# A change to a kernel

A Trainium2 kernel in Tile for eight cores. Each change is traced through the code before it is run; then its result is given, and at the end why.

## The inputs

From the reference program:

~~~python
D_MODEL = 1024
BATCH = 1
SEQ = 1024
DEPTH = 1
PLE_DIM = 256
EPS = 1e-6
GMLP_WIDTH = 1024
GMLP_GROUPS = 4
GMLP_GROUP_DIM = GMLP_WIDTH // GMLP_GROUPS
GMLP_CHUNK = 128
HGRN_HEADS = 8
HGRN_KEY_DIM = 128
HGRN_VAL_DIM = 128
HGRN_FORGET_WIDTH = HGRN_HEADS * HGRN_KEY_DIM
HGRN_WIDTH = HGRN_HEADS * HGRN_VAL_DIM
HGRN_CHUNK = 32
COL_SIZES = (GMLP_WIDTH, GMLP_WIDTH, GMLP_WIDTH, HGRN_FORGET_WIDTH, HGRN_FORGET_WIDTH, HGRN_WIDTH, HGRN_WIDTH, D_MODEL, D_MODEL)
IN_COLS = sum(COL_SIZES)
SPLIT_POINTS = tuple(int(c) for c in np.cumsum(COL_SIZES)[:-1])
kernel_name = "hybrid_gmlp_hgrn2_gated_block"
_first_inputs = setup_float32
_narrow_inputs = setup_float32
~~~

The reference program's inputs, by name, type and shape, before any split over the cores:

~~~text
x: bfloat16 [1, 1024, 1024]
p: bfloat16 [1, 1, 1024, 256]
w_in: bfloat16 [1, 1024, 9216]
gmlp_ln_g: bfloat16 [1, 1024]
gmlp_ln_b: bfloat16 [1, 1024]
gmlp_w_s: bfloat16 [1, 4, 128, 128]
gmlp_b_s: bfloat16 [1, 4, 128]
hgrn_lb_logits: bfloat16 [2, 1024]
hgrn_norm_g: bfloat16 [1, 8, 128]
w_branch_a: bfloat16 [1, 1024, 1024]
w_branch_b: bfloat16 [1, 1024, 1024]
w_out: bfloat16 [1, 1024, 1024]
g_pre: bfloat16 [1, 1024]
g_post: bfloat16 [1, 1024]
w_ple: bfloat16 [1, 256, 1024]
w_ple_gate: bfloat16 [1, 1024, 1024]
b_ple_gate: bfloat16 [1, 1024]
g_ple: bfloat16 [1, 1024]
~~~

## The kernel

This version passes the check below.

~~~python
from concourse import mybir, bass
import concourse.tile as tile
from concourse.libnrt import get_dma_mask_from_physical, logical_to_physical_core_id, PhysicalAddress
BF = mybir.dt.bfloat16
F16 = mybir.dt.float16
F32 = mybir.dt.float32
ACT = mybir.ActivationFunctionType
OP = mybir.AluOpType
AX = ("core_a", "core_b", "hbm")
EPS = 1e-6
FLOOR = 1e-4
POOL = mybir.EngineType.Pool
def input_shard_spec():
    return {
        "x": (None, AX, None),
        "gmlp_ln_g": (None, AX),
        "gmlp_ln_b": (None, AX),
        "gmlp_w_s": (None, ("core_a", "core_b"), None, None),
        "gmlp_b_s": (None, ("core_a", "core_b"), None),
        "hgrn_lb_logits": (None, AX),
        "hgrn_norm_g": (None, AX, None),
    }
def kernel(tc, ins, outs):
    nc = tc.nc
    out = outs[0]
    G = [list(range(8))]
    V, S, P, T, Y = nc.vector, nc.scalar, nc.gpsimd, nc.tensor, nc.sync
    x = ins["x"][0]
    win = ins["w_in"][0].rearrange("(k p) c -> p k c", p=128)
    with (
        tc.sbuf_pool(name="sb", bufs=1) as sb,
        tc.sbuf_pool(name="wk", bufs=2) as wk,
        tc.psum_pool(name="psA", bufs=1) as psA,
        tc.psum_pool(name="psB", bufs=4) as psB,
        tc.psum_pool(name="psC", bufs=3) as psC,
    ):
        def st(shape, dt=BF, name=None, tag=None):
            return sb.tile(shape, dt, name=name, tag=tag or name)
        def wt(shape, dt, name, tag):
            return wk.tile(shape, dt, name=name, tag=tag)
        def pa(shape, dt, name):
            return psA.tile(shape, dt, name=name, tag="a")
        def pb(shape, dt, name):
            return psB.tile(shape, dt, name=name, tag="b")
        def pc(shape, dt, name):
            return psC.tile(shape, dt, name=name, tag="c")
        hT = st([128, 8, 8, 128], BF, "hT")
        r_st = st([128, 8, 16], F32, "r_st")
        r_g = [st([128, 8, 2, 64], F16, f"r_g{w}") for w in range(2)]
        r_ya = [st([128, 8, 64], BF, f"r_ya{w}") for w in range(2)]
        r_ob = [st([128, 8, 64], BF, f"r_ob{w}") for w in range(2)]
        xo = st([128, 1024], BF, "xo")
        r_out = st([128, 8, 1024], BF, "r_out")
        coll = tc.collective(
            replica_groups=G,
            shared_outs=[hT[:], r_st[:], r_g[0][:], r_g[1][:], r_ya[0][:], r_ya[1][:], r_ob[0][:], r_ob[1][:], xo[:], r_out[:]],
            sems=11,
        )
        with coll as cc, tc.manual_schedule():
            xm = st([128, 1024], BF, "xm")
            Y.dma_start(out=xm[:, 0:512], in_=x[:, 0:512])
            S.dma_start(out=xm[:, 512:1024], in_=x[:, 512:1024])
            w = {}
            S.preload_act_table_set("exp_and_others")
            def load_w(name, col, width=128):
                w[name] = st([128, 8, width], BF, "w_" + name)
                Y.dma_start(out=w[name][:], in_=win[:, :, bass.ds(spid * width + col * 1024, width)])
            def cload(shape, src, name, dt=BF, eng=Y):
                t = st(shape, dt, name)
                eng.dma_start(out=t[:], in_=src)
                return t
            gpr = cload([8, 128], ins["g_pre"][0].rearrange("(k p) -> k p", p=128), "gpr", eng=S)
            lbl = cload([128, 2], ins["hgrn_lb_logits"].rearrange("a p -> p a"), "lbl", eng=S)
            zz = st([128, 512], BF, "zz")
            V.memset(zz[:].bitcast(F32), 0.0)
            def warm(widths):
                for n in widths:
                    wps = pc([128, 512], F32, "warm")
                    T.matmul(wps[:, 0:n], zz[:, 0:128], zz[:, 0:n], start=True, stop=True)
            warm([512] * 7)
            nh = st([128, 8], F32, "nh")
            P.memset(nh[:], -0.5)
            ident = st([128, 128], BF, "ident")
            P.memset(ident[:], 1.0)
            P.affine_select(out=ident[:], in_=ident[:], pattern=[[-1, 128]], compare_op=OP.is_equal,
                            fill=0.0, base=0, channel_multiplier=1)
            msk = st([128, 128], BF, "msk")
            P.memset(msk[:], 1.0)
            P.affine_select(out=msk[:], in_=msk[:], pattern=[[1, 128]], compare_op=OP.is_ge,
                            fill=0.0, base=0, channel_multiplier=-1)
            P.memset(msk[0:64, 64:128], 0.0)
            tril = st([128, 128], BF, "tril")
            P.memset(tril[:], 1.0)
            P.affine_select(out=tril[:], in_=tril[:], pattern=[[-1, 128]], compare_op=OP.is_ge,
                            fill=0.0, base=0, channel_multiplier=1)
            def rsq(ap):
                P.tensor_tensor(ap, ap, nh[0:ap.shape[0], 0:ap.shape[-1]], OP.pow)
            ones = st([128, 128], BF, "ones")
            V.memset(ones[:], 1.0)
            onesd = st([128, 128], BF, "onesd")
            V.memset(onesd[:], 1.0 / 128.0)
            ones32 = st([128, 128], F32, "ones32")
            V.memset(ones32[:], 1.0)
            spid = nc.sync.partition_id()
            load_w("f", 4)
            load_w("inp", 5)
            ws = cload([128, 128], ins["gmlp_w_s"][0, 0], "ws")
            po = st([128, 256], BF, "po")
            for wv in range(2):
                Y.dma_start(out=po[wv * 64:(wv + 1) * 64, :], in_=ins["p"][0, 0, bass.ds(spid * 64 + wv * 512, 64), :])
            mine = st([128, 8, 128], BF, "mine")
            ssx = st([128, 6], F32, "ssx")
            junk = wt([128, 512], BF, "junk", "qt")
            junk2 = wt([128, 512], BF, "junk2", "za")
            tpg = pa([128, 8], BF, "tpg")
            T.transpose(tpg[:], gpr[:], ident[0:8, 0:8])
            warm([512] * 1)
            for n in range(2):
                c0 = n * 512
                S.activation(junk[:, n * 256:(n + 1) * 256], xm[:, c0:c0 + 256], ACT.Square, scale=1.0 / 32.0,
                             accum_out=ssx[:, n:n + 1])
                V.scalar_tensor_tensor(junk2[:, n * 256:(n + 1) * 256], xm[:, c0 + 256:c0 + 512], 1.0 / 1024.0,
                                       xm[:, c0 + 256:c0 + 512], OP.mult, OP.mult, accum_out=ssx[:, 2 + n:3 + n])
            V.scalar_tensor_tensor(ssx[:, 4:5], ssx[:, 0:1], EPS, ssx[:, 2:3], OP.add, OP.add)
            rx = st([128, 1], F32, "rx")
            V.scalar_tensor_tensor(rx[:], ssx[:, 1:2], ssx[:, 3:4], ssx[:, 4:5], OP.add, OP.add)
            rsq(rx[:])
            gpre = st([128, 8], F32, "gpre")
            V.tensor_copy(gpre[:], tpg[:])
            dgx = st([128, 128], BF, "dgx")
            V.tensor_scalar(dgx[:], ident[:], rx[:], None, OP.mult)
            for n in range(4):
                if n == 0:
                    tps = [pool_([128, 128], F32, "tp0") for pool_ in (pc, pb)]
                else:
                    tp = pc([128, 2, 128], F32, "tp")
                for k in range(2):
                    T.matmul(tps[k][:] if n == 0 else tp[:, k, :], xm[:, (n * 2 + k) * 128:(n * 2 + k + 1) * 128], dgx[:], start=True, stop=True)
                if n == 0:
                    S.activation(mine[:, 1, :], tps[1][:], ACT.Copy, scale=gpre[:, 1:2])
                    V.tensor_scalar(mine[:, 0, :], tps[0][:], gpre[:, 0:1], None, OP.mult)
                else:
                    V.tensor_tensor(mine[:, n * 2:n * 2 + 2, :], tp[:],
                                    gpre[:, n * 2:n * 2 + 2].unsqueeze(2).to_broadcast((128, 2, 128)), OP.mult)
                inc = cc.remote_dma_broadcast_einops(
                    hT[:, :, n * 2:n * 2 + 2, :].rearrange("p r k t -> p r (k t)"),
                    mine[:, n * 2:n * 2 + 2, :].rearrange("p k t -> p (k t)"),
                    remote_sem=cc.sems[7 + n], repeat="R p f -> S p R f")
            kalls = [st([128, 9, 512], BF, f"kall{hf}") for hf in range(2)]
            for ka in kalls:
                P.memset(ka[:, 1:8, :].rearrange("p i c -> p (i c)").bitcast(F32), 0.0)
            pid = nc.partition_id()
            for arm in tc.SwitchCoreId([POOL], n=128):
                me = arm.logical % 8
                base = arm.logical - me
                ph = [logical_to_physical_core_id(base + r, node_id_4=0, trn_type="TRN2") for r in range(8)]
                half = slice((me // 4) * 64, (me // 4) * 64 + 64)
                for i in range(2):
                    to = (me % 4) * 2 + i
                    ad = PhysicalAddress.from_phys(ph[to])
                    cc.remote_dma(xo[half, :], xm[i * 64:(i + 1) * 64, :], remote_sem=cc.sems[5], pid=ad.pnc,
                                  routing_id=ad.rid, dma_engine_mask=get_dma_mask_from_physical(ph[me], ph[to]))
                n_x = sum(bin(get_dma_mask_from_physical(ph[r], ph[me])).count("1") for r in (me // 2, 4 + me // 2))
                cc.wait_inc(cc.sems[5], n_x, acquire=[xo[:]])
            for n in range(4):
                cc.wait_inc(cc.sems[7 + n], inc, acquire=[hT[:, :, n * 2:n * 2 + 2, :]])
            warm([512] * 3)
            wm = st([128, 128], BF, "wm")
            V.tensor_tensor(wm[:], ws[:], tril[:], OP.mult)
            tpw = pa([128, 128], BF, "tpw")
            T.transpose(tpw[:], wm[:], ident[:])
            wT = st([128, 128], BF, "wT")
            S.copy(wT[:], tpw[:])
            pT = st([128, 2, 128], BF, "pT")
            tpp = pb([128, 2, 128], BF, "tpp")
            for k in range(2):
                T.transpose(tpp[:, k, :], po[:, k * 128:(k + 1) * 128], ident[:])
            S.copy(pT[:], tpp[:])
            warm([512] * 3)
            w["v"] = st([128, 8, 128], BF, "w_v")
            V.tensor_copy(w["v"][:, 0, 0:1], mine[:, 7, 0:1])
            Y.dma_start(out=w["v"][:], in_=win[:, :, bass.ds(spid * 128 + 1024, 128)])
            hg = cload([128, 1], ins["hgrn_norm_g"].rearrange("a h p -> p (a h)"), "hg")
            lng = cload([128, 1], ins["gmlp_ln_g"].rearrange("a p -> p a"), "lng")
            lnb_b = cload([128, 128], ins["gmlp_ln_b"][0:1, :].to_broadcast((128, 128)), "lnb_b")
            bs_b = cload([128, 128], ins["gmlp_b_s"][0, 0:1, :].to_broadcast((128, 128)), "bs_b")
            load_w("u", 0)
            load_w("q", 3)
            load_w("zb", 6)
            load_w("za", 2)
            load_w("gate", 7, 256)
            gpostT = cload([128, 8], ins["g_post"][0].rearrange("(k p) -> p k", p=128), "gpostT")
            gpleT = cload([128, 8], ins["g_ple"][0].rearrange("(k p) -> p k", p=128), "gpleT")
            def wfull(name, kk_):
                src = ins[name][0]
                t = st([128, kk_, 1024], BF, name)
                for k in range(kk_):
                    Y.dma_start(out=t[:, k, :], in_=src[k * 128:(k + 1) * 128, :])
                return [t[:, k, :] for k in range(kk_)]
            wpl = wfull("w_ple", 2)
            wba = wfull("w_branch_a", 8)
            wbb = wfull("w_branch_b", 8)
            vbd = st([128, 8, 2, 128], BF, "vbd")
            V.memset(vbd[:].rearrange("p a b c -> p (a b c)").bitcast(F32), 0.0)
            d1 = st([128, 1024], F32, "d1")
            V.memset(d1[:], 0.0)
            ld = st([128, 8], F32, "ld")
            V.tensor_tensor(ld[:, 0:1], lbl[:, 0:1], lbl[:, 1:2], OP.subtract)
            S.activation(ld[:, 1:2], ld[:, 0:1], ACT.Tanh, scale=0.5)
            V.tensor_scalar(ld[:, 2:3], ld[:, 1:2], -0.25, 0.25, OP.mult, OP.add)
            V.tensor_scalar(ld[:, 3:4], ld[:, 1:2], 0.25, 0.75, OP.mult, OP.add)
            qs = 128.0 ** -0.5
            V.tensor_scalar(ld[:, 4:5], ld[:, 2:3], -qs, None, OP.mult)
            V.tensor_scalar(ld[:, 5:6], ld[:, 2:3], qs, None, OP.mult)
            Bc, Ac, nBs, Cs = ld[:, 2:3], ld[:, 3:4], ld[:, 4:5], ld[:, 5:6]
            def hs_(hf):
                return slice(hf * 512, (hf + 1) * 512)
            def hTw(k, hf):
                return hT[:, hf * 4:hf * 4 + 4, k, :]
            def proj_T(wt_, hf, mid=None, at=4):
                ps = pb([128, 512], F32, "pj")
                o3 = ps[:].rearrange("p (r t) -> p r t", r=4)
                for k in range(8):
                    if isinstance(mid, dict):
                        if k in mid:
                            mid[k]()
                    elif k == at and mid is not None:
                        mid()
                    T.matmul(o3, wt_[:, k, :], hTw(k, hf), start=(k == 0), stop=(k == 7))
                return ps
            def proj_tok(wt_, hf):
                ps = pb([128, 4, 128], F32, "pt")
                for i in range(4):
                    for k in range(8):
                        T.matmul(ps[:, i, :], hT[:, hf * 4 + i, k, :], wt_[:, k, :], start=(k == 0), stop=(k == 7))
                return ps
            kk = st([128, 1024], BF, "kk")
            Pc = st([128, 1024], F32, "Pc")
            iP = st([128, 1024], BF, "iP")
            CI = st([128, 128], F32, "CI")
            CE = st([128, 128], F32, "CE")
            cz = st([128, 128], F32, "cz")
            cd = st([128, 128], F32, "cd")
            V.memset(cd[:], 0.0)
            V.memset(CE[:].rearrange("p (c j) -> p c j", j=8)[:, :, 0:1], 1.0)
            vg = st([128, 8, 128], BF, "vg")
            s_st = st([128, 16], F32, "s_st")
            gu = st([128, 1024], BF, "gu")
            Sst = [st([128, 128], F32, "S0", tag="S0")]
            V.memset(Sst[0][:], 0.0)
            def f_kk(hf, th):
                S.activation(kk[:, hs_(hf)], th[:], ACT.Identity, scale=nBs, bias=Cs)
            def f_act(hf, ps):
                th = wt([128, 512], F32, "th", "th")
                S.activation(th[:], ps[:], ACT.Tanh, scale=0.5)
                return th
            def f_chain(hf, th):
                hs = hs_(hf)
                Fg = wt([128, 512], F32, "Fg", "Fg")
                if hf == 0:
                    V.tensor_scalar(Fg[:], th[:], Bc, Ac, OP.mult, OP.add)
                else:
                    S.activation(Fg[:], th[:], ACT.Identity, scale=Bc, bias=Ac)
                V.tensor_scalar(Fg[:], Fg[:], FLOOR, None, OP.max)
                f8 = Fg[:].rearrange("p (b r) -> p b r", r=8)
                d8 = d1[:, hs].rearrange("p (b r) -> p b r", r=8)
                V.tensor_copy(d8[:, :, 0:1], f8[:, :, 0:1])
                V.memset(f8[:, :, 0:1], 0.0)
                V.tensor_tensor_scan(Pc[:, hs], Fg[:], d1[:, hs], 0.0, OP.mult, OP.add)
            def c_ops():
                Bt = Pc[:].rearrange("p (b r) -> p b r", r=8)[:, :, 7]
                z8 = cz[:].rearrange("p (c j) -> p c j", j=8)
                c8 = cd[:].rearrange("p (c j) -> p c j", j=8)
                yield V.tensor_copy(cz[:], Bt)
                yield V.tensor_copy(c8[:, :, 0:1], z8[:, :, 0:1])
                yield V.memset(z8[:, :, 0:1], 0.0)
                yield V.tensor_tensor_scan(CI[:], cz[:], cd[:], 0.0, OP.mult, OP.add)
                yield V.tensor_copy(CE[:].rearrange("p (c j) -> p c j", j=8)[:, :, 1:8],
                                    CI[:].rearrange("p (c j) -> p c j", j=8)[:, :, 0:7])
            def inp_copy(hf, ps):
                S.copy(vbd[0:64, hf * 4:hf * 4 + 4, 0, :], ps[0:64, :, :])
                S.copy(vbd[64:128, hf * 4:hf * 4 + 4, 1, :], ps[64:128, :, :])
            def v_act(hf, ps):
                for i in range(4):
                    ii = hf * 4 + i
                    S.activation(vg[:, ii, :], ps[:, i, :], ACT.Gelu, accum_out=s_st[:, ii:ii + 1])
            def v_sq(hf):
                for i in range(4):
                    ii = hf * 4 + i
                    jk = wt([128, 128], BF, "jkv", "jkv")
                    V.scalar_tensor_tensor(jk[:], vg[:, ii, :], 1.0, vg[:, ii, :], OP.mult, OP.mult,
                                           accum_out=s_st[:, 8 + ii:9 + ii])
            q8 = st([128, 1024], BF, "q8")
            qp = st([128, 1024], BF, "qp")
            sc_sb = st([128, 1024], BF, "sc_sb")
            kT = st([128, 8, 128], BF, "kT")
            zb = st([128, 1024], BF, "zb")
            Sb = []
            def k_chain(hf, levels):
                hs = hs_(hf)
                ka = kalls[hf]
                B4 = Pc[:, hs].rearrange("p (c j r) -> p c j r", j=8, r=8)[:, :, :, 7]
                kb4 = ka[:, 0, :].rearrange("p (c j r) -> p c j r", j=8, r=8)
                for i in levels:
                    if i == 0:
                        V.tensor_tensor(ka[:, 0, :], iP[:, hs], kk[:, hs], OP.mult)
                        for j in range(1, 8):
                            cur = ka[:, j, :].rearrange("p (c j r) -> p c j r", j=8, r=8)
                            P.tensor_copy(cur[:, :, j, :], kb4[:, :, j, :])
                        continue
                    prev = ka[:, i - 1, :].rearrange("p (c j r) -> p c j r", j=8, r=8)
                    cur = ka[:, i, :].rearrange("p (c j r) -> p c j r", j=8, r=8)
                    V.tensor_tensor(cur[:, :, 0:i, :].rearrange("p c j r -> p c (j r)"),
                                    prev[:, :, 0:i, :].rearrange("p c j r -> p c (j r)"),
                                    B4[:, :, i - 1:i].to_broadcast((128, 8, 8 * i)), OP.mult)
            def h_kT(hf):
                tp = pa([128, 4, 128], BF, "tpk")
                for g in range(4):
                    T.transpose(tp[:, g, :], kalls[hf][:, 8, g * 128:(g + 1) * 128], ident[:])
                if hf == 0:
                    V.tensor_copy(kT[:, 0:4, :], tp[:])
                else:
                    S.copy(kT[:, 4:8, :], tp[:])
            def h_up(hf):
                ups = []
                for gp in range(2):
                    up = pc([128, 2, 256], F32, "up")
                    for g in range(2):
                        gg = hf * 4 + gp * 2 + g
                        T.matmul(up[:, g, :], kT[:, gg, :], vbd[:, gg, :, :], start=True, stop=True)
                    ups.append(up)
                return ups
            def h_state(hf, ups, c):
                ci = hf * 8 + c
                Sb.append(st([128, 128], BF, f"Sb{ci}", tag=f"Sb{ci % 8}"))
                S.copy(Sb[ci][:], Sst[ci][:])
                Sst.append(st([128, 128], F32, f"S{ci + 1}", tag=f"S{(ci + 1) % 4}"))
                V.scalar_tensor_tensor(Sst[ci + 1][:], Sst[ci][:], CI[:, ci * 8 + 7:ci * 8 + 8],
                                       ups[c // 4][:, (c // 2) % 2, (c % 2) * 128:(c % 2 + 1) * 128], OP.mult, OP.add)
            def h_q_act(hf, ps):
                qt = wt([128, 512], BF, "qt", "qt")
                S.activation(qt[:], ps[:], ACT.Silu)
                return qt
            def h_q(hf, qt):
                hs = hs_(hf)
                V.tensor_tensor(q8[:, hs], qt[:], Pc[:, hs], OP.mult)
                V.tensor_tensor(qp[:, hs].rearrange("p (b r) -> p b r", r=8),
                                q8[:, hs].rearrange("p (b r) -> p b r", r=8),
                                CE[:, hf * 64:(hf + 1) * 64].unsqueeze(2).to_broadcast((128, 64, 8)), OP.mult)
            def h_score(hf):
                sc = pc([128, 512], F32, "sc")
                for g in range(4):
                    t0 = g * 128
                    q4 = q8[:, hf * 512 + t0:hf * 512 + t0 + 128].rearrange("p (c j r) -> p c j r", j=8, r=8)
                    o4 = sc[:, t0:t0 + 128].rearrange("p (c j r) -> p c j r", j=8, r=8)
                    for i in range(8):
                        T.matmul(o4[:, :, i, :], kalls[hf][:, i, t0:t0 + 128], q4[:, :, i, :], start=True, stop=True)
                return sc
            def h_mask(hf, sc):
                V.tensor_tensor(sc_sb[:, hs_(hf)].rearrange("p (g t) -> p g t", t=128),
                                sc[:].rearrange("p (g t) -> p g t", t=128),
                                msk[:].unsqueeze(1).to_broadcast((128, 4, 128)), OP.mult)
            def h_out(hf):
                op = pc([128, 512], F32, "op")
                for g in range(4):
                    gg = hf * 4 + g
                    for c in range(2):
                        ci = gg * 2 + c
                        lc = g * 128 + c * 64
                        tt = slice(hf * 512 + lc, hf * 512 + lc + 64)
                        T.matmul(op[:, lc:lc + 64], vbd[:, gg, c, :], sc_sb[:, tt], start=True, stop=False)
                        T.matmul(op[:, lc:lc + 64], Sb[ci][:], qp[:, tt], start=False, stop=True)
                osq = wt([128, 512], BF, "osq", "sq")
                S.activation(osq[:], op[:], ACT.Square)
                return op, osq
            def h_ss(hf, osq):
                ss = pa([128, 4], F32, "ss")
                for g in range(4):
                    T.matmul(ss[:, g:g + 1], osq[:, g * 128:(g + 1) * 128], ones[:, 0:1], start=True, stop=True)
                return ss
            def h_rs4(ss):
                rs4 = wt([128, 4], F32, "rs4", "rs4")
                V.tensor_scalar(rs4[:], ss[:], 1.0 / 128, EPS, OP.mult, OP.add)
                rsq(rs4[:])
                return rs4
            def h_t1(hf, op):
                t1 = wt([128, 512], F32, "t1", "th")
                V.scalar_tensor_tensor(t1[:], op[:], hg[:], zb[:, hs_(hf)], OP.mult, OP.mult)
                return t1
            def h_dg(rs4):
                dg = wt([128, 512], BF, "dg", "dg")
                for g in range(4):
                    V.tensor_scalar(dg[:, g * 128:(g + 1) * 128], ident[:], rs4[:, g:g + 1], None, OP.mult)
                return dg
            def h_rs(dg):
                rs = pa([128, 512], F32, "rs")
                T.matmul(rs[:], ones[:], dg[:], start=True, stop=True)
                return rs
            def h_ob(hf, t1, rs):
                V.tensor_tensor(zb[:, hs_(hf)], t1[:], rs[:], OP.mult)
            def h_send(hf):
                return cc.remote_dma_broadcast_einops(r_ob[hf][:], zb[:, hs_(hf)].rearrange("p (s f) -> p s f", s=8),
                                                      remote_sem=cc.sems[1 + hf], rearrange="R p S f -> S p R f")
            tg_st = [st([128, 8, 2, 64], F16, f"tgs{wv}") for wv in range(2)]
            def gate_half(hf, i, mid=None, at=4):
                pg = proj_T(w["gate"][:, :, i * 128:(i + 1) * 128], hf, mid, at)
                S.activation(tg_st[hf][:, :, i, :], pg[:].rearrange("p (s f) -> p s f", f=64), ACT.Tanh, scale=0.5)
            def gate_send(hf):
                return cc.remote_dma_broadcast_einops(
                    r_g[hf][:].rearrange("p r i f -> p r (i f)"), tg_st[hf][:].rearrange("p s i f -> p s (i f)"),
                    remote_sem=cc.sems[(1, 3)[hf]], rearrange="R p S f -> S p R f")
            def gmlp_b(wT):
                bwp = pa([128, 128], F32, "bwp")
                T.matmul(bwp[:], lnb_b[:], wT[:], start=True, stop=False)
                T.matmul(bwp[:], onesd[:], bs_b[:], start=False, stop=True)
                bw = st([128, 128], F32, "bw")
                S.copy(bw[:], bwp[:])
                return bw
            mu = st([128, 8], F32, "mu")
            va = st([128, 8], F32, "va")
            nmr = st([128, 8], F32, "nmr")
            def gmlp_stats():
                lst = st([128, 16], F32, "lst")
                V.tensor_reduce(lst[:], r_st[:].rearrange("p r f -> p f r"), mybir.AxisListType.X, OP.add)
                V.tensor_scalar(mu[:], lst[:, 0:8], 1.0 / 1024, None, OP.mult)
                msq = st([128, 8], F32, "msq")
                V.tensor_tensor(msq[:], mu[:], mu[:], OP.mult)
                V.scalar_tensor_tensor(va[:], lst[:, 8:16], 1.0 / 1024, msq[:], OP.mult, OP.subtract)
                V.tensor_scalar(va[:], va[:], 0.0, EPS, OP.max, OP.add)
                rsq(va[:])
            def gmlp_vn(hf):
                for i in range(hf * 4, hf * 4 + 4):
                    if hf == 0:
                        V.tensor_scalar(vg[:, i, :], vg[:, i, :], mu[:, i:i + 1], va[:, i:i + 1], OP.subtract, OP.mult)
                        continue
                    S.activation(vg[:, i, :], vg[:, i, :], ACT.Identity, scale=va[:, i:i + 1], bias=nmr[:, i:i + 1])
            def za_act(hf, pz):
                za = wt([128, 512], BF, "za", "za")
                S.activation(za[:], pz[:], ACT.Silu)
                return za
            def za_mul(hf, za):
                V.tensor_tensor(gu[:, hs_(hf)], gu[:, hs_(hf)], za[:], OP.mult)
            def gmlp_mm(hf, wT):
                gp = pc([128, 4, 128], F32, "gp")
                for n in range(4):
                    T.matmul(gp[:, n, :], vg[:, hf * 4 + n, :], wT[:], start=True, stop=True)
                return gp
            def gmlp_out(hf, gp, bw):
                hs = hs_(hf)
                gt = wt([128, 4, 128], BF, "gt", "sq")
                V.scalar_tensor_tensor(gt[:], gp[:], lng[:], bw[:].unsqueeze(1).to_broadcast((128, 4, 128)), OP.mult, OP.add)
                V.tensor_tensor(gu[:, hs], gt[:].rearrange("p n t -> p (n t)"), gu[:, hs], OP.mult)
            def gmlp_send(hf):
                hs = hs_(hf)
                return cc.remote_dma_broadcast_einops(r_ya[hf][:], gu[:, hs].rearrange("p (s f) -> p s f", s=8),
                                                      remote_sem=cc.sems[1 + hf], rearrange="R p S f -> S p R f")
            xoT = st([128, 8, 128], BF, "xoT")
            def own_T():
                tpx = pa([128, 8, 128], BF, "tpx")
                for k in range(8):
                    T.transpose(tpx[:, k, :], xo[:, k * 128:(k + 1) * 128], ident[:])
                S.copy(xoT[:], tpx[:])
            fps = [pb([128, 512], F32, f"fps{hf}") for hf in range(2)]
            ip0 = pb([128, 4, 128], F32, "pt")
            pair = [[(i, k) for i in range(4) for k in (2 * p_, 2 * p_ + 1)] for p_ in range(4)]
            IPO = (pair[0], pair[1], pair[2][:4], pair[2][4:] + pair[3])
            for kp in range(4):
                for hf in range(2):
                    for k in (2 * kp, 2 * kp + 1):
                        T.matmul(fps[hf][:].rearrange("p (r t) -> p r t", r=4), w["f"][:, k, :], hTw(k, hf),
                                 start=(k == 0), stop=(k == 7))
                for i, k in IPO[kp]:
                        T.matmul(ip0[:, i, :], hT[:, i, k, :], w["inp"][:, k, :], start=(k == 0 and i == 0), stop=(k == 7 and i == 3))
            th0 = f_act(0, fps[0])
            th1 = f_act(1, fps[1])
            f_chain(0, th0)
            f_chain(1, th1)
            f_kk(0, th0)
            S.preload_act_table_set("natural_log_exp_and_others")
            def inv_P(hf):
                S.activation(d1[:, hs_(hf)], Pc[:, hs_(hf)], ACT.Ln)
                S.activation(iP[:, hs_(hf)], d1[:, hs_(hf)], ACT.Exp, scale=-1.0)
            inv_P(0)
            ip1 = proj_tok(w["inp"], 1)
            inp_copy(0, ip0)
            inv_P(1)
            inp_copy(1, ip1)
            f_kk(1, th1)
            S.preload_act_table_set("gelu_and_others")
            fill = c_ops()
            for lv in range(9):
                k_chain(0, range(lv, lv + 1))
                next(fill, None)
            v0 = proj_tok(w["v"], 0)
            v1 = proj_tok(w["v"], 1)
            u0 = proj_T(w["u"], 0)
            box = {}
            def mid_up0():
                box["up0"] = h_up(0)
            u1 = proj_T(w["u"], 1, {5: lambda: h_kT(0)})
            v_act(0, v0)
            v_act(1, v1)
            S.activation(gu[:, 0:512], u0[:], ACT.Gelu)
            S.activation(gu[:, 512:1024], u1[:], ACT.Gelu)
            S.preload_act_table_set("silu_and_others")
            k_chain(1, range(0, 4))
            pq0 = proj_T(w["q"], 0, {2: mid_up0})
            ups0 = box["up0"]
            for c in range(2):
                h_state(0, ups0, c)
                k_chain(1, range(4 + c, 5 + c))
            qt0 = h_q_act(0, pq0)
            for c in range(2, 4):
                h_state(0, ups0, c)
                k_chain(1, range(4 + c, 5 + c))
            h_q(0, qt0)
            def mid_b():
                box["bw"] = gmlp_b(wT)
            pq1 = proj_T(w["q"], 1, {6: mid_b})
            bw = box["bw"]
            for c in range(4, 8):
                h_state(0, ups0, c)
            sc0 = h_score(0)
            k_chain(1, range(8, 9))
            qt1 = h_q_act(1, pq1)
            h_mask(0, sc0)
            pz0 = proj_T(w["zb"], 0)
            S.activation(zb[:, 0:512], pz0[:], ACT.Silu)
            h_q(1, qt1)
            own_T()
            op0, osq0 = h_out(0)
            v_sq(0)
            v_sq(1)
            inc_st = cc.remote_dma_broadcast_einops(r_st[:], s_st[:], remote_sem=cc.sems[0], repeat="R p f -> S p R f")
            def mid_ss0():
                box["ss0"] = h_ss(0, osq0)
            pz1 = proj_T(w["zb"], 1, {3: lambda: h_kT(1), 7: mid_ss0})
            t10 = h_t1(0, op0)
            rs40 = h_rs4(box["ss0"])
            S.activation(zb[:, 512:1024], pz1[:], ACT.Silu)
            ups1 = h_up(1)
            sc1 = h_score(1)
            for c in range(0, 3):
                h_state(1, ups1, c)
            dg0 = h_dg(rs40)
            def mid_rs0():
                box["rs0"] = h_rs(dg0)
            pza0 = proj_T(w["za"], 0, mid_rs0)
            h_state(1, ups1, 3)
            h_mask(1, sc1)
            h_state(1, ups1, 4)
            h_ob(0, t10, box["rs0"])
            inc_ob = h_send(0)
            for c in range(5, 8):
                h_state(1, ups1, c)
            cc.wait_inc(cc.sems[0], inc_st, acquire=[r_st[:]])
            gmlp_stats()
            za0 = za_act(0, pza0)
            pza1 = proj_T(w["za"], 1)
            op1, osq1 = h_out(1)
            za1 = za_act(1, pza1)
            t11 = h_t1(1, op1)
            za_mul(0, za0)
            def mid_ss1():
                box["ss1"] = h_ss(1, osq1)
            def mid_rs1():
                box["rs1"] = h_rs(dg1)
            gate_half(0, 0, mid_ss1)
            rs41 = h_rs4(box["ss1"])
            V.scalar_tensor_tensor(nmr[:], mu[:], -1.0, va[:], OP.mult, OP.mult)
            gmlp_vn(0)
            dg1 = h_dg(rs41)
            gmlp_vn(1)
            gate_half(0, 1)
            gp0 = gmlp_mm(0, wT)
            inc_g = gate_send(0)
            gmlp_out(0, gp0, bw)
            inc_ya = gmlp_send(0)
            gate_half(1, 0, mid_rs1, 2)
            gp1 = gmlp_mm(1, wT)
            h_ob(1, t11, box["rs1"])
            inc_ob = h_send(1)
            za_mul(1, za1)
            gmlp_out(1, gp1, bw)
            inc_ya = gmlp_send(1)
            gate_half(1, 1)
            inc_g = gate_send(1)
            cc.wait_inc(cc.sems[1], inc_ob + inc_ya + inc_g, acquire=[r_ob[0][:], r_ya[0][:], r_g[0][:]])
            cc.wait_inc(cc.sems[2], inc_ob + inc_ya, acquire=[r_ob[1][:], r_ya[1][:]])
            cc.wait_inc(cc.sems[3], inc_g, acquire=[r_g[1][:]])
            wo = []
            for k, n in enumerate(("f", "inp", "v", "u", "q", "zb", "za", "gate")):
                wo.append(st([128, 1024], BF, f"wo{k}", tag="w_" + n))
                Y.dma_start(out=wo[k][:], in_=ins["w_out"][0, k * 128:(k + 1) * 128, :])
            bpg = st([128, 1024], BF, "bpg", tag="kk")
            Y.dma_start(out=bpg[:], in_=ins["b_ple_gate"][0:1, :].to_broadcast((128, 1024)))
            wg_t = st([128, 8, 8, 128], BF, "wg", tag="hT")
            wg = [wg_t[:, k, :, :].rearrange("p a b -> p (a b)") for k in range(8)]
            for k in range(8):
                Y.dma_start(out=wg[k], in_=ins["w_ple_gate"][0, k * 128:(k + 1) * 128, :])
            def mm1(ps, wt_, rhs, js, ks, bias=None, stop=True, first=True):
                for i, j in enumerate(js):
                    o = ps[:, j % ps.shape[1], :]
                    if bias is not None:
                        T.matmul(o, bias[:, j * 128:(j + 1) * 128], onesd[:, 0:64], start=(i == 0 and first), stop=False)
                    for k in ks:
                        T.matmul(o, wt_[k][:, j * 128:(j + 1) * 128], rhs[:, k, :], start=False,
                                 stop=(stop and k == 7 and j == js[-1]))
            def mm64(ps, wt_, rhs, js, bias=None):
                for j in js:
                    o = ps[:, j % ps.shape[1], :]
                    if bias is not None:
                        T.matmul(o, bias[:, j * 128:(j + 1) * 128], onesd[:, 0:64], start=True, stop=False)
                    for k in range(8):
                        T.matmul(o, wt_[k][:, j * 128:(j + 1) * 128], rhs[:, k, :],
                                 start=(k == 0 and bias is None), stop=(k == 7))
            J = range(8)
            sqh = st([128, 5, 64], BF, "sqh")
            P.memset(sqh[:, 4, :], 0.0)
            sqb = st([128, 9, 64], BF, "sqb")
            P.memset(sqb[:, 8, :], 0.0)
            def p64(name):
                return pb([128, 8, 64], F32, name)
            def h64(name):
                return [pb([128, 4, 64], F32, f"{name}{h}") for h in range(2)]
            def g16(wv):
                return r_g[wv][:].rearrange("p r i f -> p (r i) f")
            HJ = (slice(0, 4), slice(4, 8))
            def jr(h):
                return range(h * 4, h * 4 + 4)
            def stage_a1(wv):
                pya = p64("pya")
                mm64(pya, wba, r_ya[wv], J)
                ma = wt([128, 8, 64], BF, "ma", "qt")
                V.scalar_tensor_tensor(ma[:], g16(wv)[:, 0:8, :], 1.0, pya[:], OP.add, OP.mult)
                return ma
            def a2_tiles():
                return (h64("pyb"), wt([128, 8, 64], BF, "mb", "za"), wt([128, 8, 64], BF, "mg", "dg"))
            def a2_post(wv, ma, tiles, h, mid=None):
                pyb, mb, mg = tiles
                js = HJ[h]
                V.scalar_tensor_tensor(mb[:, js, :], g16(wv)[:, 8 + h * 4:12 + h * 4, :], 1.0, pyb[h][:], OP.add, OP.mult)
                if mid is not None:
                    mid()
                V.tensor_tensor(mg[:, js, :], ma[:, js, :], mb[:, js, :], OP.add)
            def b_tiles(wv):
                return (sqb if wv else wt([128, 8, 64], BF, "sq", "sq")), wt([128, 8, 64], F32, "og", "Fg")
            def b_sq(t, pout, h):
                js = HJ[h]
                S.activation(t[0][:, js, :], pout[h][:], ACT.Square, scale=0.5 / 32.0)
            def b_og(t, pout, h):
                V.tensor_tensor(t[1][:, HJ[h], :], pout[h][:], gpostT[:, HJ[h]].unsqueeze(2).to_broadcast((128, 4, 64)), OP.mult)
            def ssum(sq, n, js=range(8), ss=None):
                if ss is None:
                    ss = pa([128, 1], F32, "ss" + n)
                for j in js:
                    T.matmul(ss[:], sq[:, j:j + 2, :].rearrange("p j t -> p (j t)"), ones[:, 0:1],
                             start=(j == js[0]), stop=(j == js[-1]))
                return ss
            def b_r(wv, ss):
                rr = wt([128, 1], F32, "rr", "rr")
                V.tensor_scalar(rr[:], ss[:], 4.0, 4.0 * EPS, OP.mult, OP.add)
                rsq(rr[:])
                return rr
            def b_d(rr):
                d64 = wt([128, 64], F32, "d64", "d64")
                V.tensor_scalar(d64[:], ident[:, 0:64], rr[:], None, OP.mult)
                return d64
            def b_R(d64):
                R = pa([128, 64], F32, "R")
                T.matmul(R[:], ones32[:], d64[:], start=True, stop=True)
                return R
            def pv(t, js):
                h = js.start // 4
                return t[:, js.start - 4 * h:js.stop - 4 * h, h, :]
            def b_x1(wv, og, R, ogb, x1T, parts):
                for js in parts:
                    b_og_r(wv, og, R, ogb, js)
                    b_add(wv, ogb, x1T, js)
            def b_og_r(wv, og, R, ogb, js):
                V.tensor_tensor(ogb[:, js, :], og[:, js, :],
                                R[:].unsqueeze(1).to_broadcast((128, js.stop - js.start, 64)), OP.mult)
            def b_add(wv, ogb, x1T, js):
                V.tensor_tensor(pv(x1T, js), ogb[:, js, :], xoT[:, js, wv * 64:(wv + 1) * 64], OP.add)
            def x1_tiles():
                return wt([128, 8, 64], BF, "ogb", "sq"), wt([128, 4, 2, 64], BF, "x1T", "x1T")
            sq2s = [st([128, 9, 64], BF, f"sq2{wv}") for wv in range(2)]
            def c_tiles(wv):
                return (wt([128, 8, 64], BF, "tg", "tg"), wt([128, 4, 2, 64], BF, "eg", "eg"), sq2s[wv],
                        wt([128, 4, 2, 64], BF, "egg", "egg"))
            class KV:
                def __init__(self, t):
                    self.t = t
                def __getitem__(self, ix):
                    k = ix[1]
                    return self.t[:, k % 4, k // 4, :]
            QJ = (slice(0, 4), slice(4, 6), slice(6, 8))
            def c_tanh(t, pg, h, J_=HJ):
                S.activation(t[0][:, J_[h], :], pg[h][:], ACT.Sigmoid)
            def c_eg(wv, t, js):
                V.tensor_tensor(pv(t[1], js), t[0][:, js, :], eh[:, js, wv * 64:(wv + 1) * 64], OP.mult)
            def c_egg(wv, t, js, eng=P):
                eng.tensor_tensor(pv(t[3], js), pv(t[1], js), gpb[:, js, :], OP.mult)
            def c_sq(t, js, dup=True):
                S.activation(t[2][:, js, :], pv(t[1], js), ACT.Square, scale=1.0 / 32.0)
                if js.start == 0 and dup:
                    S.activation(t[2][:, 8, :], t[1][:, 0, 0, :], ACT.Square, scale=1.0 / 32.0)
            def c_sq_v(t, js):
                V.scalar_tensor_tensor(t[2][:, js, :], pv(t[1], js), 1.0 / 1024.0, pv(t[1], js), OP.mult, OP.mult)
            def tr(t, pool, n):
                ps = pool([128, 4, 128], F32, n)
                for j in range(4):
                    T.matmul(ps[:, j, :], t[:, j, :, :].rearrange("p h t -> p (h t)"), ident[:], start=True, stop=True)
                return ps[:].rearrange("p j c -> p (j c)")
            eps_c = st([128, 1], F32, "eps_c")
            P.memset(eps_c[:], EPS)
            def c_rs(ss):
                r2 = wt([128, 1], F32, "r2", "r2")
                S.activation(r2[:], ss[:], ACT.Sqrt, bias=eps_c[:])
                V.reciprocal(r2[:], r2[:])
                return r2
            def c_r(ss):
                r2 = wt([128, 1], F32, "r2", "r2")
                V.tensor_scalar(r2[:], ss[:], EPS, None, OP.add)
                rsq(r2[:])
                return r2
            OS = ((7, 8, 9, 10), (0, 5, 4, 6))
            fos = [st([128, 512], BF, f"fo{wv}") for wv in range(2)]
            def c_fo(wv, pe, r2, x1k, n):
                cs = slice(n * 256, (n + 1) * 256)
                V.scalar_tensor_tensor(fos[wv][:, cs], pe[:, cs], r2[:], x1k[:, cs], OP.mult, OP.add)
            def gather():
                for arm in tc.SwitchCoreId([POOL], n=128):
                    me = arm.logical % 8
                    base = arm.logical - me
                    ph = [logical_to_physical_core_id(base + r, node_id_4=0, trn_type="TRN2") for r in range(8)]
                    pa0 = PhysicalAddress.from_phys(ph[0])
                    mask = get_dma_mask_from_physical(ph[me], ph[0])
                    n = sum(bin(get_dma_mask_from_physical(ph[r], ph[0])).count("1") for r in range(1, 8))
                    for wv, h in [(wv, h) for wv in range(2) for h in OH]:
                        cs = slice(h * 256, (h + 1) * 256)
                        sem = cc.sems[OS[wv][h]]
                        if me:
                            cc.remote_dma(r_out[wv * 64:(wv + 1) * 64, me, cs], fos[wv][(h // 2) * 64:(h // 2) * 64 + 64, (h % 2) * 256:(h % 2) * 256 + 256], remote_sem=sem,
                                          pid=pa0.pnc, routing_id=pa0.rid, dma_engine_mask=mask)
                        else:
                            cc.wait_inc(sem, n, acquire=[r_out[wv * 64:(wv + 1) * 64, 1:8, cs]])
            OH = (0, 2, 1, 3)
            def self_store(eng, wv):
                eng.dma_start(out=out[0, wv * 512:wv * 512 + 64, :].rearrange("p (h c) -> h p c", h=2), in_=fos[wv][:])
            def store(wv):
                dst = out[0, wv * 512:(wv + 1) * 512, :].rearrange("(r p) d -> p r d", p=64)
                for h in OH:
                    cs = slice(h * 256, (h + 1) * 256)
                    (P if h < 2 else Y).dma_start(out=dst[:, 1:, cs], in_=r_out[wv * 64:(wv + 1) * 64, 1:, cs])
            eh = st([128, 8, 128], BF, "eh")
            def e_proj(ns):
                for n in ns:
                    ep = pc([128, 4, 128], F32, "ep")
                    for j in range(4):
                        c0 = (n * 4 + j) * 128
                        for k in range(2):
                            T.matmul(ep[:, j, :], wpl[k][:, c0:c0 + 128], pT[:, k, :], start=(k == 0), stop=(k == 1))
                    ns = slice(n * 4, n * 4 + 4)
                    S.copy(eh[:, ns, :], ep[:])
            S.preload_act_table_set("sigmoid_and_others")
            gpb = st([128, 8, 64], BF, "gpb")
            P.tensor_copy(gpb[:], gpleT[:].unsqueeze(2).to_broadcast((128, 8, 64)))
            ma0 = stage_a1(0)
            tx = (p64("pyb0"), wt([128, 8, 64], BF, "mb", "za"), wt([128, 8, 64], BF, "mg", "dg"))
            mm64(tx[0], wbb, r_ob[0], J)
            V.scalar_tensor_tensor(tx[1][:], g16(0)[:, 8:16, :], 1.0, tx[0][:], OP.add, OP.mult)
            V.tensor_tensor(tx[2][:], ma0[:], tx[1][:], OP.add)
            mg0 = tx[2]
            ma1 = stage_a1(1)
            po0 = h64("po0")
            tb0 = b_tiles(0)
            for h in range(2):
                mm64(po0[h], wo, mg0, jr(h))
                b_sq(tb0, po0, h)
                b_og(tb0, po0, h)
            ta = a2_tiles()
            P.tensor_tensor(sqh[:, 0:4, :], tb0[0][:, 0:4, :], tb0[0][:, 4:8, :], OP.add)
            mm64(ta[0][0], wbb, r_ob[1], jr(0))
            a2_post(1, ma1, ta, 0)
            mm64(ta[0][1], wbb, r_ob[1], range(4, 6))
            ss0 = ssum(sqh, "0", range(4))
            rr0 = b_r(0, ss0)
            mm64(ta[0][1], wbb, r_ob[1], range(6, 8))
            box["d"] = None
            a2_post(1, ma1, ta, 1, lambda: box.update(d=b_d(rr0)))
            d640 = box["d"]
            mg1 = ta[2]
            e_proj((0,))
            e_proj((1,))
            po1 = h64("po1")
            tb1 = b_tiles(1)
            R0 = b_R(d640)
            ogb0, x1t0 = x1_tiles()
            b_x1(0, tb0[1], R0, ogb0, x1t0, HJ)
            x1T0 = KV(x1t0)
            mm64(po1[0], wo, mg1, range(0, 4))
            b_sq(tb1, po1, 0)
            b_og(tb1, po1, 0)
            mm64(po1[1], wo, mg1, jr(1))
            b_sq(tb1, po1, 1)
            b_og(tb1, po1, 1)
            pg0 = [pb([128, 4, 64], F32, "pg00"), pb([128, 2, 64], F32, "pg01"), pb([128, 2, 64], F32, "pg02")]
            tc0 = c_tiles(0)
            mm64(pg0[0], wg, x1T0, range(0, 2), bias=bpg)
            ss1 = ssum(tb1[0], "1")
            mm64(pg0[0], wg, x1T0, range(2, 4), bias=bpg)
            c_tanh(tc0, pg0, 0, QJ)
            d641 = b_d(b_r(1, ss1))
            mm64(pg0[1], wg, x1T0, range(4, 6), bias=bpg)
            c_tanh(tc0, pg0, 1, QJ)
            c_eg(0, tc0, QJ[0])
            c_egg(0, tc0, QJ[0])
            mm1(pg0[2], wg, x1T0, (6,), range(0, 5), bpg, False)
            R1 = b_R(d641)
            ogb1, x1t1 = x1_tiles()
            x1T1 = KV(x1t1)
            b_og_r(1, tb1[1], R1, ogb1, HJ[0])
            c_eg(0, tc0, QJ[1])
            c_egg(0, tc0, QJ[1])
            c_sq(tc0, QJ[0])
            mm1(pg0[2], wg, x1T0, (6,), range(5, 8), None, False)
            mm1(pg0[2], wg, x1T0, (7,), range(8), bpg, True, False)
            c_tanh(tc0, pg0, 2, QJ)
            px0 = tr(x1t0, pc, "px")
            b_add(1, ogb1, x1t1, HJ[0])
            c_eg(0, tc0, QJ[2])
            c_egg(0, tc0, QJ[2])
            b_og_r(1, tb1[1], R1, ogb1, HJ[1])
            b_add(1, ogb1, x1t1, HJ[1])
            for js in QJ[1:]:
                c_sq(tc0, js)
            x1k0 = wt([128, 512], BF, "x1k", "x1k")
            S.copy(x1k0[:], px0)
            pg1 = [pb([128, 4, 64], F32, "pg10"), pb([128, 2, 64], F32, "pg11"), pb([128, 2, 64], F32, "pg12")]
            tc1 = c_tiles(1)
            mm1(pg1[0], wg, x1T1, range(4), (), bpg, False)
            mm1(pg1[1], wg, x1T1, (4, 5), (), bpg, False)
            mm1(pg1[2], wg, x1T1, (6, 7), (), bpg, False)
            mm1(pg1[0], wg, x1T1, range(4), range(0, 4), None, False)
            s20 = ssum(tc0[2], "20")
            r20 = c_r(s20)
            mm1(pg1[0], wg, x1T1, (0, 1), range(4, 8), None, False)
            pe0 = tr(tc0[3], pc, "pe")
            mm1(pg1[0], wg, x1T1, (2, 3), range(4, 8))
            c_tanh(tc1, pg1, 0, QJ)
            c_fo(0, pe0, r20, x1k0, 0)
            c_eg(1, tc1, QJ[0])
            mm1(pg1[1], wg, x1T1, (4, 5), range(8))
            c_tanh(tc1, pg1, 1, QJ)
            c_sq(tc1, QJ[0], False)
            c_fo(0, pe0, r20, x1k0, 1)
            V.scalar_tensor_tensor(tc1[2][:, 8, :], tc1[1][:, 0, 0, :], 1.0 / 1024.0, tc1[1][:, 0, 0, :], OP.mult, OP.mult)
            mm1(pg1[2], wg, x1T1, (6, 7), range(8))
            c_eg(1, tc1, QJ[1])
            c_egg(1, tc1, QJ[0], V)
            c_tanh(tc1, pg1, 2, QJ)
            S.preload_act_table_set("sqrt_and_others")
            c_eg(1, tc1, QJ[2])
            c_sq_v(tc1, QJ[1])
            c_sq_v(tc1, QJ[2])
            px1 = tr(x1t1, pc, "px")
            s21 = ssum(tc1[2], "21")
            c_egg(1, tc1, HJ[1], V)
            pe1 = tr(tc1[3], pc, "pe")
            x1k1 = wt([128, 512], BF, "x1k", "x1k")
            V.tensor_copy(x1k1[:, 0:256], px1[:, 0:256])
            r21 = c_rs(s21)
            S.copy(x1k1[:, 256:512], px1[:, 256:512])
            c_fo(1, pe1, r21, x1k1, 0)
            c_fo(1, pe1, r21, x1k1, 1)
            gather()
            with tc.If(pid == 0):
                self_store(Y, 0)
                store(0)
                self_store(Y, 1)
                store(1)
~~~

## The check

Each version is built for the chip and then run in the instruction-level simulator with its race detector on. The run must end, and the outputs must be finite and agree with the reference within bounds. A version can fail by a data race, a semaphore race, a deadlock, NaN or inf, wrong values, a read of memory that it has not written, or a refusal by the build. The simulator fills memory that was never written with NaN and refuses most reads of bytes that still belong to an earlier tile. Tile gives a tile its slot at its first write; tiles of one tag take their slots in the order in which the code first writes them, while other ready work may be reordered; a deadlock over slots is found when the kernel is built.

## Change 1, to the kernel above

~~~diff
--- before.py
+++ after.py
@@ -49,12 +49,12 @@
         r_g = [st([128, 8, 2, 64], F16, f"r_g{w}") for w in range(2)]
         r_ya = [st([128, 8, 64], BF, f"r_ya{w}") for w in range(2)]
         r_ob = [st([128, 8, 64], BF, f"r_ob{w}") for w in range(2)]
-        xo = st([128, 1024], BF, "xo")
+        xoT = st([128, 2, 8, 64], BF, "xoT")
         r_out = st([128, 8, 1024], BF, "r_out")
         coll = tc.collective(
             replica_groups=G,
-            shared_outs=[hT[:], r_st[:], r_g[0][:], r_g[1][:], r_ya[0][:], r_ya[1][:], r_ob[0][:], r_ob[1][:], xo[:], r_out[:]],
-            sems=11,
+            shared_outs=[hT[:], r_st[:], r_g[0][:], r_g[1][:], r_ya[0][:], r_ya[1][:], r_ob[0][:], r_ob[1][:], xoT[:], r_out[:]],
+            sems=12,
         )
         with coll as cc, tc.manual_schedule():
             xm = st([128, 1024], BF, "xm")
@@ -146,6 +146,11 @@
                     hT[:, :, n * 2:n * 2 + 2, :].rearrange("p r k t -> p r (k t)"),
                     mine[:, n * 2:n * 2 + 2, :].rearrange("p k t -> p (k t)"),
                     remote_sem=cc.sems[7 + n], repeat="R p f -> S p R f")
+            tpx = pa([128, 8, 128], BF, "tpx")
+            for k in range(8):
+                T.transpose(tpx[:, k, :], xm[:, k * 128:(k + 1) * 128], ident[:])
+            xmT = st([128, 2, 8, 64], BF, "xmT")
+            S.copy(xmT[:].rearrange("p i k t -> p k i t"), tpx[:].rearrange("p k (i t) -> p k i t", i=2))
             kalls = [st([128, 9, 512], BF, f"kall{hf}") for hf in range(2)]
             for ka in kalls:
                 P.memset(ka[:, 1:8, :].rearrange("p i c -> p (i c)").bitcast(F32), 0.0)
@@ -154,14 +159,14 @@
                 me = arm.logical % 8
                 base = arm.logical - me
                 ph = [logical_to_physical_core_id(base + r, node_id_4=0, trn_type="TRN2") for r in range(8)]
-                half = slice((me // 4) * 64, (me // 4) * 64 + 64)
+                half = me // 4
                 for i in range(2):
                     to = (me % 4) * 2 + i
                     ad = PhysicalAddress.from_phys(ph[to])
-                    cc.remote_dma(xo[half, :], xm[i * 64:(i + 1) * 64, :], remote_sem=cc.sems[5], pid=ad.pnc,
+                    cc.remote_dma(xoT[:, half, :, :], xmT[:, i, :, :], remote_sem=cc.sems[5], pid=ad.pnc,
                                   routing_id=ad.rid, dma_engine_mask=get_dma_mask_from_physical(ph[me], ph[to]))
                 n_x = sum(bin(get_dma_mask_from_physical(ph[r], ph[me])).count("1") for r in (me // 2, 4 + me // 2))
-                cc.wait_inc(cc.sems[5], n_x, acquire=[xo[:]])
+                cc.wait_inc(cc.sems[5], n_x, acquire=[xoT[:]])
             for n in range(4):
                 cc.wait_inc(cc.sems[7 + n], inc, acquire=[hT[:, :, n * 2:n * 2 + 2, :]])
             warm([512] * 3)
@@ -454,12 +459,6 @@
                 hs = hs_(hf)
                 return cc.remote_dma_broadcast_einops(r_ya[hf][:], gu[:, hs].rearrange("p (s f) -> p s f", s=8),
                                                       remote_sem=cc.sems[1 + hf], rearrange="R p S f -> S p R f")
-            xoT = st([128, 8, 128], BF, "xoT")
-            def own_T():
-                tpx = pa([128, 8, 128], BF, "tpx")
-                for k in range(8):
-                    T.transpose(tpx[:, k, :], xo[:, k * 128:(k + 1) * 128], ident[:])
-                S.copy(xoT[:], tpx[:])
             fps = [pb([128, 512], F32, f"fps{hf}") for hf in range(2)]
             ip0 = pb([128, 4, 128], F32, "pt")
             pair = [[(i, k) for i in range(4) for k in (2 * p_, 2 * p_ + 1)] for p_ in range(4)]
@@ -527,15 +526,15 @@
             pz0 = proj_T(w["zb"], 0)
             S.activation(zb[:, 0:512], pz0[:], ACT.Silu)
             h_q(1, qt1)
-            own_T()
-            op0, osq0 = h_out(0)
             v_sq(0)
             v_sq(1)
+            def mid_o0():
+                box["o0"] = h_out(0)
             inc_st = cc.remote_dma_broadcast_einops(r_st[:], s_st[:], remote_sem=cc.sems[0], repeat="R p f -> S p R f")
             def mid_ss0():
-                box["ss0"] = h_ss(0, osq0)
-            pz1 = proj_T(w["zb"], 1, {3: lambda: h_kT(1), 7: mid_ss0})
-            t10 = h_t1(0, op0)
+                box["ss0"] = h_ss(0, box["o0"][1])
+            pz1 = proj_T(w["zb"], 1, {2: mid_o0, 4: lambda: h_kT(1), 7: mid_ss0})
+            t10 = h_t1(0, box["o0"][0])
             rs40 = h_rs4(box["ss0"])
             S.activation(zb[:, 512:1024], pz1[:], ACT.Silu)
             ups1 = h_up(1)
@@ -681,7 +680,7 @@
                 V.tensor_tensor(ogb[:, js, :], og[:, js, :],
                                 R[:].unsqueeze(1).to_broadcast((128, js.stop - js.start, 64)), OP.mult)
             def b_add(wv, ogb, x1T, js):
-                V.tensor_tensor(pv(x1T, js), ogb[:, js, :], xoT[:, js, wv * 64:(wv + 1) * 64], OP.add)
+                V.tensor_tensor(pv(x1T, js), ogb[:, js, :], xoT[:, wv, js, :], OP.add)
             def x1_tiles():
                 return wt([128, 8, 64], BF, "ogb", "sq"), wt([128, 4, 2, 64], BF, "x1T", "x1T")
             sq2s = [st([128, 9, 64], BF, f"sq2{wv}") for wv in range(2)]
@@ -724,7 +723,7 @@
                 V.tensor_scalar(r2[:], ss[:], EPS, None, OP.add)
                 rsq(r2[:])
                 return r2
-            OS = ((7, 8, 9, 10), (0, 5, 4, 6))
+            OS = ((7, 8, 9, 10), (0, 11, 4, 6))
             fos = [st([128, 512], BF, f"fo{wv}") for wv in range(2)]
             def c_fo(wv, pe, r2, x1k, n):
                 cs = slice(n * 256, (n + 1) * 256)
~~~

### Trace

1. The hunks in order.
 - `xo` [128,1024] becomes `xoT` [128,2,8,64] in pool `sb`; `shared_outs` follows; `sems` goes from 11 to 12.
 - Eight transposes of `xm` into a new `tpx` (psA, tag "a"), then `S.copy` into a new `xmT` [128,2,8,64].
 - The exchange sends `xmT[:, i, :, :]` into `xoT[:, half, :, :]` with `half` an integer; the acquire names `xoT`.
 - The old `xoT` tile and `own_T` are removed.
 - The call of `own_T()` goes; `h_out(0)` moves from before `v_sq` into `proj_T(w["zb"], 1)` at k=2; `h_kT(1)` moves from k=3 to k=4; `osq0`/`op0` become `box["o0"]`.
 - `b_add` reads `xoT[:, wv, js, :]`.
 - `OS[1][1]` goes from 5 to 11.

2. Names and space. After the change no line uses `xo`; its send, acquire and transposes are all edited or removed. `xoT` is created once, so its tag has one tile. Per partition, `xo` took 1024*2 = 2048 B and the new `xoT` takes 2*8*64*2 = 2048 B. The old inner `xoT` took 2048 B and `xmT` takes 2048 B. The sum does not change.

3. Who writes `xmT`, and is the layout right? `T.transpose(tpx[:, k, :], xm[:, k*128:(k+1)*128], ident[:])` gives tpx[d,k,tok] = xm[tok, k*128+d]. The copy views both sides as p k i t, so xmT[d,i,k,t] = tpx[d,k,i*64+t]. For k=0, i=0, t=0 that is xm[0,d]; for k=3, i=1, t=5 it is xm[69, 384+d]; for k=7, i=1, t=63 it is xm[127, 896+d]. All 2*8*64 columns are written, so no byte stays NaN.

4. Are these operands legal? `tpx` is bf16 with a bf16 input, 8*128*2 = 2048 B, exactly one bank. The Trainium skill's page on PSUM says a 2-byte transpose writes words in pairs, which is right for unit step and even runs aligned to 4 bytes. Each output run is 128 elements at offset 256k bytes, so this holds. A 2-byte transpose also clears the bank's bits and overwrites; nothing accumulates in that bank between the eight. ScalarE reads bf16 from PSUM, which is allowed at any element-aligned address, and writes SBUF. The output has three free dimensions with steps 64, 512 and 1, all inside a partition's row. The input collapses to a contiguous run. Legal.

5. The psA slot, one buffer. First writes run `tpg`, `tpx`, `tpw`, and so on. Could `tpx` wait for ever on `tpg`? `tpg` is read by `V.tensor_copy(gpre[:], tpg[:])`, before the matmuls for `mine`, and that copy needs only the transpose of `gpr`. `tpx` is then freed by `S.copy(xmT...)`, whose sole need is the eight transposes. `tpw` follows that. `fps` and the projection tiles are in psB. No cycle.

6. Exchange indices. For me=0, half=0, i=0,1 goes to cores 0 and 1. For me=5, half=1, to = (5%4)*2+i = 2, 3. For me=7, half=1, to = 6, 7. Receiver 2 gets half 0 from me=1 and half 1 from me=5; `(me // 2, 4 + me // 2)` for me=2 is (1, 5). The two writes are disjoint halves of `xoT`, and together cover it. Source and destination are both [128,8,64], 1024 contiguous bytes per partition. The total stays 128 KiB per send.

7. Does `n_x` still count right? It sums mask bits of the two senders, and the mask arguments are the same. Does the increment count depend on partitions? The gather sends 64 rows and the old exchange 64 rows under the same popcount rule; the new one has 128, which any power of two up to 16 still divides. The internals of `remote_dma` are left out, but its expected count is formed from the mask in every printed use, with no partition count in it.

8. Ordering on both ends. The Pool-issued send reads `xmT`, written by ScalarE; the dependency is on an ordinary tile, and the copy comes before the switch in program order. ScalarE does not wait for Pool's exchange there, so no cycle arises: the copy needs only TensorE, and TensorE's transposes need `xm`, `ident` and the slot. At the receiver nothing writes `xoT` locally any more, and `acquire=[xoT[:]]` marks all of it before the first reader, `b_add`, a VectorE instruction. Removing `own_T` removed no wait: the wait on `cc.sems[5]` stands where it did.

9. `b_add`. The old operand was `xoT[:, js, wv*64:(wv+1)*64]` with columns in token order, rows half*64+t of `xo`. The new one is `xoT[:, wv, js, :]`, where index 1 is the sender's half. Token half*64+t maps to [half, k, t], so wv equals half. Shapes are [128,4,64] for both members of `HJ`, and match `pv(x1T, js)`. Values are the same bits, since a transposed bf16 is moved, not rounded.

10. The move of `h_out(0)`. `proj_T` takes the dictionary branch: k=2 runs `mid_o0`, k=4 `h_kT(1)`, k=7 `mid_ss0`. So `box["o0"]` exists before `mid_ss0` reads element 1, and `h_t1` reads element 0 after the call. `box` is created well before.
 Does the `start=True` of `h_out` break the open accumulation of `pz1`? `pz1` is a psB tile and `op` a psC tile; two live tiles never share a bank, and `first_mm` clears only its own bank. `tpk` and `ss0` are in psA. Closed.

11. Waits inside that projection. TensorE at k=2 needs `sc_sb` from `h_mask(0)`, `qp` from `h_q(0)` and `Sb[0..7]`; all are issued earlier. At k=4 it needs `k_chain(1, range(8, 9))`, issued before `h_mask(0, sc0)`, and the psA slot from `bwp`, freed by the copy to `bw`. At k=7 it needs the Square of `op` and the slot of `tpk`. ScalarE's order is Silu of `pz0`, Square, copy to `kT`, then Silu of `pz1`. Square needs the k=2 matmuls and the copy the k=4 transposes; neither waits on k=7. No cycle.

12. Slots around it. psC first writes remain up, up, `sc0`, `op0`, up, up, `sc1`. `op0` needs one of the first three to be free: the `up` tiles are read by `h_state(0, ...)` up to c=7, already issued, and `sc0` by `h_mask(0)`. The wk tag "sq" keeps its order `osq0`, `osq1`, `gt`. `Sb8` reuses `Sb0` only in `h_state(1, ups1, 0)`, after `pz1`, so `h_out(0)` still reads the older tiles first. psB order is `pz0`, `pz1` as before.

13. `v_sq` before `h_out(0)`. `v_sq` reads `vg` and writes `s_st`; `h_out` touches neither. `inc_st` still follows both calls, so the sent statistics are complete.

14. Semaphores. `sems=12` gives indices 0 to 11, so 11 is in range. It is incremented only by the gather sends for wv=1, h=1 and waited on only by core 0 with `n`. `cc.sems[5]` now has one use. Twelve are few against the 256 per core in the Trainium skill's overview, though the builder's own share is not printed. Both `OS` rows still have distinct entries, so no two gather pieces share a semaphore.

15. Weighing. No fault was found. The riskiest new access is VectorE's direct read of remotely written `xoT` in `b_add`; the line `cc.wait_inc(cc.sems[5], n_x, acquire=[xoT[:]])` closes it, with both halves filled as step 6 shows. The moved `h_out(0)` is closed by the separate pools and the ScalarE order of step 11. What remains open is how `remote_dma` treats a 3-D operand. The forecast is that the version passes.

Verdict before the run: it passes the check (chance of passing: 87 in 100).

### Result

The version passed the check.

## Why change 1 passed

A near version failed with a semaphore race:

~~~text
concourse.bass_interp.WorkerRaceCondition: Worker process crashed during simulation: 1 (exit code 1)
Worker 1 raised bass_rust.SemaphoreRace: core 6 (I-2145) increments semaphore 106:collective_5_88 from 24 to 32 and is ordered neither after DVE's earlier waits for it nor after every update those waits counted: on hardware it may be what one of them saw instead.
~~~

From that version to this one:

~~~diff
--- before.py
+++ after.py
@@ -55,5 +55,5 @@
             replica_groups=G,
             shared_outs=[hT[:], r_st[:], r_g[0][:], r_g[1][:], r_ya[0][:], r_ya[1][:], r_ob[0][:], r_ob[1][:], xoT[:], r_out[:]],
-            sems=11,
+            sems=12,
         )
         with coll as cc, tc.manual_schedule():
@@ -724,5 +724,5 @@
                 rsq(r2[:])
                 return r2
-            OS = ((7, 8, 9, 10), (0, 5, 4, 6))
+            OS = ((7, 8, 9, 10), (0, 11, 4, 6))
             fos = [st([128, 512], BF, f"fo{wv}") for wv in range(2)]
             def c_fo(wv, pe, r2, x1k, n):
~~~

`cc.wait_inc(cc.sems[5], n_x, acquire=[xoT[:]])` executes nothing by default (settled fact); the wait falls on the first later access of the acquired buffer. In the kernel above that was TensorE's transposes of `xo` in `own_T()`, ahead of `h_out(0)`, whose result feeds `h_send(0)`. Every core waits for those broadcasts before its tail, so a gather send on `cc.sems[5]` was ordered after that wait.

With `own_T` gone, the first access of `xoT` is VectorE's `xoT[:, wv, js, :]` in `b_add`, after core 0's last broadcast, `gate_send(1)`. Nothing then tells core 6 that core 0 has waited, or that every increment this wait counts has arrived. The near version kept `(0, 5, 4, 6)`, and its message says so: core 6 raises `collective_5_88` "from 24 to 32" and "is ordered neither after DVE's earlier waits for it nor after every update those waits counted". The target is likely core 0, since every gather send goes to `ph[0]`. Such an increment could stand in for the exchange's count and let `b_add` read early.

`(0, 11, 4, 6)` with `sems=12` leaves slot 5 to the exchange alone. Slots 7 to 10 and 0 are still reused, but their first reads (`hT` projections, `gmlp_stats`) come before later broadcasts of the same core. The rule comes from the message.

On a chip. No chip run of this version is shown, and a pass in the simulator leaves that open.

The trace in hindsight. The forecast was right, but the main risk was only half reached. Step 14 came closest: it saw that `cc.sems[5]` "now has one use" and that 11 serves only the gather, but not why sharing 5 had become unsafe.

Step 8 is false: "Removing `own_T` removed no wait: the wait on `cc.sems[5]` stands where it did." The declaration stands, but the executed wait moved from TensorE's transposes to VectorE in `b_add`, past core 0's last broadcast. Step 15 names the right access, but closes only its data, not the semaphore's reuse.

The pass settles the doubt in steps 7 and 15 about `remote_dma` with a three-dimensional operand and its count, in the simulator only.

To carry over. When a change removes the early reader of a remotely written buffer, find the engine and place where its count is now first waited for, then check that each later remote increment reusing that semaphore is still ordered after that wait or after every increment that the wait counted.
